# A change to a kernel

A Trainium2 kernel in raw Bass. Each change is traced through the code before it is run; then its result is given, and at the end why.

## The inputs

From the reference program:

~~~python
D_MODEL = 1024
BATCH = 1
SEQ = 512
DEPTH = 1
DEC_BATCH = 8
DEC_SEQ = 8
PAST_LEN = 1024
PAGE_SIZE = 128
POOL_WIDTH = D_MODEL // 2
POOL_WINDOWS = (2, 4, 8, 16)
POOL_GROUPS = len(POOL_WINDOWS)
POOL_GROUP_WIDTH = POOL_WIDTH // POOL_GROUPS
POOL_STATE = max(POOL_WINDOWS) - 1
HEAD_DIM = 64
N_HEADS = (D_MODEL - POOL_WIDTH) // HEAD_DIM
N_KV = 2
REP = N_HEADS // N_KV
NSA_WIDTH = N_HEADS * HEAD_DIM
KV_WIDTH = N_KV * HEAD_DIM
L_CMP = 32
STRIDE = 16
L_SEL = 64
TOP_N = 16
WINDOW = 512
N_BUCKETS = 32
MAX_DIST = 128
D_FF = ((8 * D_MODEL // 3 + 127) // 128) * 128
IN_WIDTH = POOL_WIDTH + NSA_WIDTH + 6 * KV_WIDTH + 3 * N_HEADS
ALPHA = (2.0 * DEPTH) ** 0.25
BETA = (8.0 * DEPTH) ** -0.25
Q_BLOCK = 64
LN_EPS = 1e-5
NEG = -1e30
kernel_name = "hymba_pool_nsa_macaron_decode_step"
~~~

The reference program's inputs, by name, type and shape:

~~~text
x_prompt: float32 [1, 512, 1024]
x_sample: float32 [8, 8, 1024]
c_prompt: float32 [1, 1024]
c_sample: float32 [8, 1024]
cache_k_cmp: float32 [1, 80, 128, 2, 64]
cache_v_cmp: float32 [1, 80, 128, 2, 64]
cache_k_slc: float32 [1, 80, 128, 2, 64]
cache_v_slc: float32 [1, 80, 128, 2, 64]
page_table: int32 [8, 8]
state_k_win: float32 [1, 8, 512, 2, 64]
state_v_win: float32 [1, 8, 512, 2, 64]
state_pool: float32 [1, 8, 15, 512]
w_ada: float32 [1, 1024, 9216]
b_ada: float32 [1, 9216]
ln_gain: float32 [1, 3, 1024]
ln_bias: float32 [1, 3, 1024]
w_ffn1_in: float32 [1, 1024, 5632]
w_ffn1_out: float32 [1, 2816, 1024]
w_ffn2_in: float32 [1, 1024, 5632]
w_ffn2_out: float32 [1, 2816, 1024]
w_in: float32 [1, 1024, 1816]
w_phi_k1: float32 [1, 2048, 64]
w_phi_k2: float32 [1, 64, 64]
w_phi_v1: float32 [1, 2048, 64]
w_phi_v2: float32 [1, 64, 64]
cmp_pos: float32 [1, 32, 64]
w_pool: float32 [1, 4, 128, 128]
pool_scale: float32 [1, 512]
w_out: float32 [1, 1024, 1024]
rel_bias: float32 [8, 32]
~~~

## The kernel

This version passes the check below. Parts that the changes do not touch are left out, as marked.

~~~python
from contextlib import ExitStack
import numpy as np
import concourse.bass as bass
from concourse import mybir
F32 = mybir.dt.float32
F32R = mybir.dt.float32r
I32 = mybir.dt.int32
ALU = mybir.AluOpType
ACT = mybir.ActivationFunctionType
AX = mybir.AxisListType
P = 128
D = 1024
KT = D // P
TP = 512
NB = 8
NI = 8
TS = NB * NI
T = TP + TS
# ... lines 19 to 21 left out
FT = FF // P
NH, NG, REP, DH = 8, 2, 4, 64
PAST, PAGE = 1024, 128
NPG = PAST // PAGE
WIN = 512
LC, STR = 32, 16
CP = (TP - LC) // STR + 1
# ... lines 29 to 39 left out
EOFF = 128
BTW = EOFF + PAST + NI
BWW = EOFF + WIN + NI
WCH = KT * P
OUTK = (8, 7, 7)
# ... lines 45 to 47 left out
CH0, SL0 = {}, {}
_c, _s = 0, [0, 0]
for _n, _k, _a, _b in PHASES:
    CH0[_n], SL0[_n] = _c, tuple(_s)
# ... lines 52 to 58 left out
ACOL = 256
# ... lines 60 to 66 left out
def build(nc, x_prompt, x_sample, c_prompt, c_sample, cache_k_cmp, cache_v_cmp, cache_k_slc, cache_v_slc,
# ... lines 68 to 72 left out
    ds = bass.ds
    with ExitStack() as ctx:
        def sb(name, shape, dt=F32, where=ctx):
            return where.enter_context(nc.sbuf_tensor(name, shape, dt))
        def sem(name):
            return ctx.enter_context(nc.semaphore(name))
        XT = sb("XT", [P, KT, T])
        RAW = sb("RAW", [P, 2, WCH])
        WH = sb("WH", [P, 2, WCH], F32R)
        WL = sb("WL", [P, 2, WCH], F32R)
        AW = sb("AW", [P, 2, WCH])
# ... lines 84 to 87 left out
        IDN = sb("IDN", [P, P])
        ONE = sb("ONE", [P, P])
        IX = sb("IX", [1, NB * NPG], I32)
# ... lines 91 to 103 left out
        AR2N, AR1N = 2 * KT * T, 2 * FT * T
        AR2 = sb("AR2", [P, AR2N])
        AR1 = sb("AR1", [P, AR1N])
        def carve(ar, size, sizes):
            at, out = 0, {}
            for name, n in sizes:
                out[name] = ar[:, at:at + n]
                at += n
            assert at <= size, (at, size)
            return out
# ... lines 114 to 119 left out
        ps = ctx.enter_context(nc.psum_tensor("ps", [P, 8, 512], F32))
        BTD = nc.dram_tensor("bt_dram", [NH, BTW], F32, kind="Internal").ap()
        BWD = nc.dram_tensor("bw_dram", [NH, BWW], F32, kind="Internal").ap()
# ... lines 123 to 125 left out
        chunk_mm = sem("chunk_mm")
# ... lines 127 to 129 left out
        ada_mm = sem("ada_mm")
# ... lines 131 to 139 left out
        ix_in = sem("ix_in")
# ... lines 141 to 171 left out
        def load_chunk(sp, n, slot, parts, inc_before):
            sp.wait_ge(split_done, n + 1)
            for dst, src in parts:
                sp.dma_start(dst, src).then_inc(raw_full[slot], 16)
        DMAS = {"ffn1_in": 1, "ffn1_out": 1, "w_in": 2, "w_out": 3, "ffn2_in": 1, "ffn2_out": 1}
# ... lines 177 to 193 left out
        def product(pe, n, wslot, uslot, k0, nk, RH, RL, first, last, made=None):
# ... lines 195 to 212 left out
        def split_args(ph, j, it=None, per=0):
# ... lines 214 to 216 left out
            first = (slot - CH0[ph]) % 2
            k = (j - first) // 2
            full = landed(ph, slot, k)
            if it is not None:
                n = n + it * per
                full = full + it * (16 * DMAS[ph] * (per // 2))
# ... lines 223 to 330 left out
        def ffn_pe(pe, i):
# ... lines 332 to 346 left out
            def out_body(it, ada):
                for s in range(2):
                    pe.wait_ge(slot_free[s], SL0[b][s] + 1 + it)
                    k0 = 0
# ... lines 351 to 438 left out
        def ffn_sp(sp, i, w1, w2):
# ... lines 440 to 452 left out
            def out_body(it, ada):
                for j in range(6):
                    slot = (CH0[b] + j) % 2
                    c = j % 3
                    k0, nk = sum(OUTK[:c]), OUTK[c]
# ... lines 458 to 468 left out
        def ada_load(sp, n, half):
            sp.wait_ge(ada_mm, n * 2 + (half + 1))
            sp.dma_start(AW[:, half, :].rearrange("p (k n) -> p k n", k=4),
                         wav[:, 4 * half:4 * half + 4, ds(n * ACOL, ACOL)]).then_inc(ada_full[half], 16)
        def ada_part(pe, n, odd, half, pre=None):
            if half == 0:
                pe.wait_ge(ada_s, n + 1)
            if pre is None:
                pe.wait_ge(ada_full[half], (n - ADA_PRE) * 16 + 16)
                src = AW[:, half, :]
            else:
                pe.wait_ge(apre_full[n], 16)
                src = pre[:, half * 4 * ACOL:(half + 1) * 4 * ACOL]
# ... lines 482 to 485 left out
            mm.then_inc(ada_mm, 1)
# ... lines 487 to 492 left out
        def ada_copy(act, n, odd, late):
            act.wait_ge(ada_mm, n * 2 + 4)
            act.wait_ge(ada_sum, n + 1 + late)
            nc.scalar.activation(T2[:, 1, odd * ACOL:(odd + 1) * ACOL], ps[:, 6 + odd, 0:ACOL], ACT.Copy).then_inc(ada_s, 1)
# ... lines 497 to 518 left out
        def ada_evac_out(dve):
            dve.wait_ge(ada_sum, 2 + ADA_PRE + 1 + ADA_IN + ADA_OUT)
            ada_evac(2 * (ADA_PRE + ADA_IN), 5, 0, 2 * ADA_OUT)
            nc.vector.tensor_scalar(ADA[:, SCALE[2]:SCALE[2] + 8, :], ADA[:, SCALE[2]:SCALE[2] + 8, :], 1.0, None, ALU.add)
# ... lines 523 to 531 stand in the diff
        MKC, MVC, MKS, MVS, MKW, MVW, MG = 8, 9, 10, 11, 12, 13, 14
        win_done = sem("win_done")
        nat_t = sem("nat_t")
        nat_a, nat_d = sem("nat_a"), sem("nat_d")
        kv_out = sem("kv_out")
        def win_parts(slot, c0, c1):
            wv = w_in[0].rearrange("(k p) n -> p k n", p=P)
            dst = RAW[:, slot, :].rearrange("p (k n) -> p k n", k=KT)
            return [(dst[:, :, 0:64], wv[:, :, c0]), (dst[:, :, 64:128], wv[:, :, c1])]
        NATG = []
        for t in range(5):
            NATG.append((t, (MKC, MVC, MKS, MVS), NAT[:, t, 0:512]))
            NATG.append((t, (MKW, MVW), NAT[:, t, 512:768]))
        for k, t in enumerate((3, 4)):
            NATG.append((t, (0, 1, 2, 3), NATP[:, k, :]))
# ... lines 547 to 565 stand in the diff
            load_chunk(sp, n0 + 14, slot, [(dst[:, :, 12 * q:12 * q + 12], wv[:, :, 1792 + 12 * q:1804 + 12 * q])
                                           for q in range(2)], None)
            n0 = CH0["w_out"]
            wo = w_out[0]
            def out_load(q, j):
                slot = (n0 + j) % 2
                cols = ds((q + j) * P, P)
                dst = RAW[:, slot, :].rearrange("p (k n) -> p k n", k=KT)
                load_chunk(sp, q + (n0 + j), slot,
                           [(dst[:, 0:4, :], wo[0:512, cols].rearrange("(k p) n -> p k n", p=P))]
                           + [(dst[64 * g:64 * g + 64, 4:8, :],
                               wo[512 + 256 * g:768 + 256 * g, cols].rearrange("(r d) n -> d r n", d=DH)) for g in range(2)],
                           None)
            out_load(0, 0)
            out_load(0, 1)
# ... lines 581 to 602 stand in the diff
                sp.dma_start(AWF[64 * b:64 * b + 64, 1032:1032 + WIN + NI],
                             bass.AP(BWD.tensor, EOFF - 7, [[BWW, NH], [1, NI], [1, WIN + NI]])).then_inc(gs_in, 16)
            sp.wait_ge(kv_out, 16 * KV_STORES)
            sp.wait_ge(rev_done, 2)
            for c, src in enumerate((s_vs[0], s_vw[0, :, WIN - NI:WIN])):
                sp.dma_start(VNW[0:NI, :, c, :], src.rearrange("b i g d -> i b (g d)")).then_inc(vnw_in, 16)
            sp.wait_ge(gd_out, 48)
            with nc.allow_non_contiguous_dma(reason="a few gates"):
                for b in range(2):
                    for c in range(3):
                        sp.dma_start(GR[64 * b:64 * b + 64, :, c:c + 1],
                                     bass.AP(GD.tensor, c * NB * 64 + b * 64, [[1, 64], [128, 4], [1, 1]])).then_inc(gr_in, 16)
            sp.wait_ge(vc_ready, 1)
            with sp.Fori(0, 4) as it:
                sp.wait_ge(sk_t, it * 6 + 6)
                for b in range(2):
                    for j in range(NPG):
                        if j % 4 < 3:
                            key_page(sp, it, b, j)
                    sp.dma_start(KWN[:, b], state_k_win[0, ds(it * 2 + b, 1)].rearrange("a (j p) g d -> p (a j) (g d)", p=P)).then_inc(kwn_full, 16)
            with sp.Fori(1, 4) as it:
# ... lines 624 to 630 stand in the diff
            nc.gpsimd.memset(VCP[:, :], 0.0).then_inc(phi_zero, 1)
            nc.gpsimd.memset(v1["QB"][:, :], 0.0)
            for c in range(3):
                pool.dma_start(GD[c].rearrange("b h i -> h b i"),
                               QT[NH * c:NH * c + NH, MG, TP:T].rearrange("h (b i) -> h b i", b=NB)).then_inc(gd_out, 16)
# ... lines 636 to 640 left out
            for k, (dp, dsm) in enumerate(((p_kc, s_kc), (p_vc, s_vc), (p_ks, s_ks), (p_vs, s_vs), (p_kw, s_kw), (p_vw, s_vw))):
                c = k * P
                if k == 0:
                    pool.wait_ge(nat_a, NA_KV)
                    pool.wait_ge(nat_d, ND_KV)
                pool.dma_start(dp[0, 0].rearrange("(t p) g d -> p t (g d)", p=P), NAT[:, 0:4, c:c + P]).then_inc(kv_out, 16)
                row = dsm[0] if k < 4 else dsm[0, :, WIN - NI:WIN]
                pool.dma_start(row.rearrange("b t g d -> b t (g d)"), NAT[0:TS, 4, c:c + P]).then_inc(kv_out, 16)
            for dst, src in ((s_kw, state_k_win), (s_vw, state_v_win)):
                pool.dma_start(dst[0, :, 0:WIN - NI].rearrange("b t g d -> b (t g d)").rearrange("b (x y) -> b x y", y=1024),
                               src[0, :, NI:WIN].rearrange("b t g d -> b (t g d)").rearrange("b (x y) -> b x y", y=1024)).then_inc(kv_out, 16)
            pool.dma_start(s_pool[0, :, 0:PST - NI], state_pool[0, :, NI:PST]).then_inc(kv_out, 16)
            pool.wait_ge(nat_a, NA_ALL)
            pool.wait_ge(nat_d, ND_ALL)
            pool.dma_start(p_pool[0, 0], NATP[P - PST:P, 0, :]).then_inc(natp_out, 16)
            pool.dma_start(s_pool[0, :, PST - NI:PST], NATP[0:TS, 1, :]).then_inc(natp_out, 16)
# ... lines 657 to 659 left out
            pool.wait_ge(nat_t, 12)
# ... lines 661 to 695 left out
            pool.sem_inc(on_done, 1)
            pool.wait_ge(o_t, 4)
            pool.wait_ge(vnw_in, 32)
            with pool.Fori(0, 4) as it:
# ... lines 700 to 703 left out
                nc.gpsimd.tensor_copy(KTW[:, :, WIN:WIN + NI],
                                      QT[:, MKW, ds(it * 16 + TP, 16)].rearrange("p (b i) -> p b i", b=2)).then_inc(sq_copy, 1)
                pool.wait_ge(sav_done, it + 1)
                for b in range(2):
                    pool.dma_start(VWN[:, b], state_v_win[0, ds(it * 2 + b, 1)].rearrange("a (j p) g d -> p (a j) (g d)", p=P)).then_inc(vwn_full, 16)
                    for j in range(NPG):
                        page = pool.value_load(IX[0:1, ds(it * 16 + (b * NPG + j), 1)], min_val=0, max_val=79)
                        pool.dma_start(VSN[:, b, j, :], cache_v_slc[0, ds(page, 1)].rearrange("a p g d -> (a p) (g d)")).then_inc(vsn_full, 16)
                nc.gpsimd.tensor_copy(VCSS[0:CS], VCN[0:CS, ds(it * 2, 2), :])
                nc.gpsimd.tensor_copy(VNWS[0:NI], VNW[0:NI, ds(it * 2, 2)]).then_inc(sv_copy, 1)
        KV_STORES = 12 + 2 + 1
        NA_KV, ND_KV, NA_ALL, ND_ALL = 5, 5, 6, 6
# ... lines 716 to 721 stand in the diff
                for j in range(2):
                    pe.wait_ge(slot_free[j], SL0[a][j] + 1 + it)
                    product(pe, it * 2 + (CH0[a] + j), (CH0[a] + j) % 2, j, 0, KT, UH, UL, True, True,
                            made=KT if j == 0 else None)
# ... lines 726 to 740 stand in the diff
            pe.wait_ge(pos_in, 16)
            nc.tensor.transpose(ps[:, 5, 0:LP], POSN[0:LP, :], IDN[0:LP, 0:LP]).then_inc(pos_t, 1)
            pe.wait_ge(spn_in, 16)
            for g in range(4):
                mm = nc.tensor.transpose(ps[:, 6, g * 120:g * 120 + 120], SPN[0:120, g * P:(g + 1) * P], IDN[0:120, 0:120])
            mm.then_inc(spn_t, 1)
# ... lines 747 to 766 stand in the diff
                        o = r * P + t * 32
                        mm = nc.tensor.matmul(ps[:, g, o:o + 32], QT[64 * g:64 * g + 64, 4 + r, t * P:(t + 1) * P],
                                              KCP[64 * g:64 * g + 64, 0:32], start=True, stop=True)
            mm.then_inc(cs_mm, 1)
            pe.wait_ge(cp_ready, 1)
            for h in range(NH):
# ... lines 773 to 787 left out
            with pe.Fori(0, REP) as it:
                pe.wait_ge(qs_ready, it + 1)
                def scores(i):
# ... lines 791 to 793 left out
                    nc.tensor.matmul(ps[:, i % 4, 0:n], QS[64 * g:64 * g + 64, t * P:(t + 1) * P],
                                     QT[64 * g:64 * g + 64, (MKS, MKW)[br], 0:n], start=True, stop=True).then_inc(s_mm, 1)
# ... lines 796 to 825 left out
            pe.wait_ge(wpl_in, 16)
# ... lines 827 to 839 left out
            def turn_keys(it):
                pe.wait_ge(ksn_full, it * 256 + 256)
                pe.wait_ge(kwn_full, it * 32 + 32)
                for k in range(6):
                    pe.wait_ge(sk_a, it * 6 + (k + 1))
                    for j in range(4):
                        src = KSN[:, k // 2, 4 * (k % 2) + j, :] if k < 4 else KWN[:, k - 4, j, :]
                        mm = nc.tensor.transpose(ps[:, 4 + k % 2, j * P:(j + 1) * P], src, IDN[:, :])
                    mm.then_inc(sk_t, 1)
            def pair_pe(it, last):
# ... lines 850 to 911 left out
                nc.tensor.transpose(ps[:, 6, 256:384], OW[:, :], IDN[:, :]).then_inc(so_t, 1)
# ... lines 913 to 922 left out
        def attn_act(act):
            a = "w_in"
            def evac(m, s, scale, n):
                act.wait_ge(chunk_mm, n + 3)
                dst = QT[:, ds(m, 1), :].rearrange("p a (h t) -> p (a h) t", h=2)
                nc.scalar.activation(dst, psv(s), ACT.Copy, scale=scale).then_inc(slot_free[s], 1)
            for m0, its, scale in ((0, 2, 1.0), (4, 2, QSC), (8, 3, 1.0)):
                with act.Fori(0, its) as it:
                    for j in range(2):
                        n, slot, full = split_args(a, m0 + j + 1, it, 2)
                        hi(act, n, slot, full)
                        evac(it * 2 + (m0 + j), j, scale, it * 2 + (CH0[a] + m0 + j))
            hi(act, *split_args("w_out", 0))
            act.wait_ge(chunk_mm, CH0[a] + 14 + 3)
# ... lines 937 to 948 stand in the diff
            act.wait_ge(spn_t, 1)
# ... lines 950 to 963 stand in the diff
            act.wait_ge(phi_zero, 1)
            for t in range(4):
                cp = nc.scalar.activation(VCP[32 * t:32 * t + CP, :], ps[0:CP, 2, 0:P], ACT.Copy)
            cp.then_inc(vc_ready, 1)
# ... lines 968 to 976 stand in the diff
            with act.Fori(0, REP) as it:
                for i in range(16):
                    g, t, br = item(i)
                    n = (t + 1) * P
# ... lines 981 to 983 left out
                    if i % 2 == 1:
# ... lines 985 to 988 left out
                        nc.scalar.activation(PT[:, 0, 0:nk], ps[:, 4, 0:nk], ACT.Copy).then_inc(pt_a, 1)
            for r in range(2):
                act.wait_ge(o_t, r + 1)
                nc.scalar.activation(QT[:, 4 + r, 0:TP], ps[:, r, :], ACT.Copy).then_inc(o_a, 1)
# ... lines 993 to 997 left out
            def keys(it):
                act.wait_ge(ss_mm, it + 1)
                for k in range(6):
                    act.wait_ge(sk_t, it * 6 + (k + 7))
                    dst = KTS[:, k // 2, 512 * (k % 2):512 * (k % 2) + 512] if k < 4 else KTW[:, k - 4, 0:512]
                    nc.scalar.activation(dst, ps[:, 4 + k % 2, :], ACT.Copy).then_inc(sk_a, 1)
            def pair_act(it, load, last):
# ... lines 1005 to 1009 left out
                nc.scalar.activation(SPC[0:CS, :], ps[0:CS, 6, 0:P], ACT.Copy).then_inc(spc_ev, 1)
# ... lines 1011 to 1014 left out
                nc.scalar.activation(SPT[:, 0:512], ps[:, 4, :], ACT.Copy).then_inc(sp_a, 1)
# ... lines 1016 to 1021 left out
                nc.scalar.activation(SPT[:, 1024:1536], ps[:, 4, :], ACT.Copy).then_inc(sp_a, 1)
# ... lines 1023 to 1040 left out
            for m in range(KT):
                nc.scalar.activation(UH[:, m, :], QT[:, m, :], ACT.Copy).then_inc(uh_done, 1)
            for j in range(8):
                hi(act, *split_args(*next_chunk("w_out", j)))
        def attn_dve(dve):
            a = "w_in"
# ... lines 1047 to 1072 stand in the diff
            nc.vector.drain()
            dve.wait_ge(cs_mm, 1)
            for g in range(NG):
                nc.vector.tensor_tensor(v1["PCX"][:, g * 512:g * 512 + 512], ps[:, g, :], v1["CB"][:, g * 512:g * 512 + 512], ALU.add)
            nc.vector.drain()
            nc.vector.tensor_reduce(NM8[:, :, :], PCX[:, :, :, :], AX.X, ALU.min)
# ... lines 1079 to 1085 left out
            nc.vector.scalar_tensor_tensor(out=v1["PCX"][:, :], in0=v1["CB"][:, :], scalar=BIG / 10, in1=v1["PCX"][:, :],
                                           op0=ALU.is_lt, op1=ALU.mult).then_inc(cp_ready, 1)
# ... lines 1088 to 1100 left out
            nc.vector.tensor_copy(QS, QT[:, 4, 0:TP]).then_inc(qs_ready, 1)
            with dve.Fori(0, REP) as it:
# ... lines 1103 to 1120 left out
                nc.vector.tensor_copy(QS.unsqueeze(1), QT[:, ds(it + 5, 1), 0:TP]).then_inc(qs_ready, 1)
# ... lines 1122 to 1130 left out
                for g in range(NG):
                    dve.wait_ge(added[g], it + 1)
                    nc.vector.tensor_tensor(TMPO[g], ps[:, 6 + g, :].rearrange("p (c t n) -> p c t n", c=2, t=4),
                                            WGT[:, g].unsqueeze(3).to_broadcast([P, 2, 4, DH]), ALU.mult).then_inc(comb[g], 1)
# ... lines 1135 to 1144 left out
            with dve.Fori(0, 4) as it:
# ... lines 1146 to 1148 left out
                nc.vector.tensor_reduce(NMC, SX[:, XC0:XC0 + CS], AX.X, ALU.min).then_inc(scx, 1)
# ... lines 1150 to 1160 left out
                nc.vector.tensor_reduce(NMW, SX[:, XW0:XC0], AX.X, ALU.min).then_inc(sx_win, 1)
# ... lines 1162 to 1182 left out
                nc.vector.tensor_reduce(NMS, SX[:, 0:PAST + NI], AX.X, ALU.min).then_inc(sx_slc, 1)
                dve.wait_ge(sp_t, it * 4 + 2)
                nc.vector.tensor_copy(SPT[:, 512:1024], ps[:, 5, :]).then_inc(sp_d, 1)
                dve.wait_ge(sp_t, it * 4 + 4)
                nc.vector.tensor_copy(SPT[0:NI, 1536:1792], ps[0:NI, 5, 0:256]).then_inc(sp_d, 1)
# ... lines 1188 to 1200 left out
                nc.vector.tensor_tensor(OW[:, 0:DH], OW[:, 0:DH], SO[:, 2], ALU.add).then_inc(ow_ready, 1)
                nc.vector.drain()
            for m in range(KT):
                dve.wait_ge(uh_done, KT * 2 + m + 1)
                nc.vector.tensor_tensor(UL[:, m, :], QT[:, m, :], UH[:, m, :].bitcast(F32), ALU.subtract).then_inc(u_split, 1)
            nc.vector.memset(RS[:, :], 0.0)
            nc.vector.drain()
            dve.wait_ge(ln_out, KT)
            for j in range(8):
                n, slot, _f = split_args(*next_chunk("w_out", j))
                lo(dve, n, slot)
# ... lines 1212 to 1225 stand in the diff
        KSN = v3["KSN"].rearrange("p (b j n) -> p b j n", b=2, j=NPG)
        KWN = v3["KWN"].rearrange("p (b j n) -> p b j n", b=2, j=4)
        VWN = v3["VWN"].rearrange("p (b j n) -> p b j n", b=2, j=4)
        KTS = v3["KTS"].rearrange("p (b t) -> p b t", b=2)
        KTW = v3["KTW"].rearrange("p (b t) -> p b t", b=2)
        base4 = PAST + NI + WIN + NI + 2 * PAST + 4 * WIN
        v4 = carve(AR2[:, base4:AR2N], AR2N - base4, [("X", 4 * 512), ("PT", 2 * 512)])
# ... lines 1233 to 1235 left out
        VCN = v1["VCN"].rearrange("p (b n) -> p b n", b=NB)
        KCS, KCP, VCP = v1["KCS"], v1["KCP"], v1["VCP"]
        GN = v1["GN"].rearrange("p (c h t) -> p c h t", c=3, h=NH)
        GR = v1["GR"][:, 0:12].rearrange("p (a c) -> p a c", a=4)
        QB = v1["QB"].rearrange("p (b n) -> p b n", b=NB)
        WPL = v1["WPL"].rearrange("p (g n) -> p g n", g=4)
        PX = v1["PX"]
        G = v1["G"].rearrange("p (h n) -> p h n", h=NH)
        CB = v1["CB"].rearrange("p (h t c) -> p h t c", h=NH, t=4)
        PTC = v1["CB"].rearrange("p (h n) -> p h n", h=NH)
        PCX = v1["PCX"].rearrange("p (h t c) -> p h t c", h=NH, t=4)
# ... lines 1247 to 1256 stand in the diff
        WGT = MU[:, 32:48].rearrange("p (g c t) -> p g c t", g=2, c=2)
        NM8 = MU[:, 48:80].rearrange("p (h t) -> p h t", h=NH)
        SUMC = MU[:, 80:112].rearrange("p (h t) -> p h t", h=NH)
        WC = MU[:, 112:144].rearrange("p (h t) -> p h t", h=NH)
        BV = MU[:, 144:146]
        TMPO = [v.rearrange("p (c t n) -> p c t n", c=2, t=4) for v in (T2[:, 0, 0:512], RS[:, 0:512])]
        GD = nc.dram_tensor("gate_dram", [3, NB, NH, NI], F32, kind="Internal").ap()
        phi_zero = sem("phi_zero")
        phi_full = sem("phi_full")
        phi2_full = sem("phi2_full")
        pos_in = sem("pos_in")
# ... lines 1268 to 1274 stand in the diff
        pconv = sem("pconv")
# ... lines 1276 to 1282 stand in the diff
        spn_in, spn_t, exs_ready = sem("spn_in"), sem("spn_t"), sem("exs_ready")
        pooled = sem("pooled")
        wpl_in = sem("wpl_in")
        pm_mm, pm_done = sem("pm_mm"), sem("pm_done")
        cs_mm, cx_ready, cp_ready, ct2_ready = sem("cs_mm"), sem("cx_ready"), sem("cp_ready"), sem("ct2_ready")
# ... lines 1288 to 1295 stand in the diff
        VCSS = v5["VCSS"].rearrange("p (b n) -> p b n", b=2)
        VNWS = v5["VNWS"].rearrange("p (b c n) -> p b c n", b=2, c=2)
        SO = v5["SO"].rearrange("p (c n) -> p c n", c=3)
        XW0, XC0 = PAST + NI, PAST + NI + WIN + NI
# ... lines 1300 to 1321 left out
        sx_win, sx_slc = sem("sx_win"), sem("sx_slc")
        sp_slc, sp_win = sem("sp_slc"), sem("sp_win")
        sp_t, sp_a, sp_d = sem("sp_t"), sem("sp_a"), sem("sp_d")
        sav_done, so_comb = sem("sav_done"), sem("so_comb")
# ... lines 1326 to 1344 stand in the diff
                for g in range(NG):
# ... lines 1346 to 1363 stand in the diff
                for g in range(NG):
                    mm = nc.tensor.matmul(ps[64 * g:64 * g + 64, 4 + kv, 0:NB * CS], WPHI[:, kv, l, :],
                                          KT8[:, g, :, l:l + 8 * (CS - 1) + 1:8], start=(l == 0), stop=(l == LP - 1))
            mm.then_inc(conv_done, 1)
        def prompt_blocks(eng, kv):
            for g in range(NG):
                for q in range(2):
                    src = QT[64 * g:64 * g + 64, MKC + kv, :]
                    src = bass.AP(src.tensor, src.offset + q, [list(src.ap[0]), [2, LP], [STR, CP]])
                    dst = PM[64 * q:64 * q + 64, kv, g, :, 0:CP]
                    if kv:
                        nc.scalar.activation(dst, src, ACT.Copy)
                    else:
                        nc.vector.tensor_copy(dst, src)
            for g in range(NG):
                if kv:
                    nc.scalar.activation(PM[:, kv, g, :, CP], ps[:, 5, 0:LP], ACT.Copy).then_inc(pm_ready, 1)
# ... lines 1381 to 1403 stand in the diff
        def key_pages_act(act, it):
            for b in range(2):
                for j in range(3, NPG, 4):
                    key_page(act, it, b, j)
        def compress_gelu(act, kv):
            act.wait_ge(pconv, kv + 1)
            act.wait_ge(conv_done, kv + 1)
# ... lines 1411 to 1415 left out
            nc.scalar.activation(HG[:, NB * CS:NB * CS + CP], ps[:, 6 + kv, 0:CP], ACT.Gelu_apprx_tanh,
                                 bias=BV[:, kv:kv + 1]).then_inc(hg_ready, 1)
        block = ctx.enter_context(nc.Block())
        @block.sync
        def _(sp):
            sp.dma_start(CN[0:1, :], c_prompt).then_inc(c_in, 16)
            sp.dma_start(CN[1:NC, :], c_sample).then_inc(c_in, 16)
            for at, src in ((PV_BADA, b_ada[0].rearrange("(t p) -> t p", p=P)),
# ... lines 1424 to 1426 left out
                sp.dma_start(PVN[at:at + src.shape[0], :], src).then_inc(vec_in, 16)
            for t in range(4):
                sp.dma_start(XN[:, t, :], x_prompt[0, t * P:(t + 1) * P, :]).then_inc(x_in, 16)
            sp.dma_start(XN[0:TS, 4, :], x_sample.rearrange("b t n -> (b t) n")).then_inc(x_in, 16)
            sp.dma_start(TAB[0:NH, :], rel_bias).then_inc(tab_in, 16)
            sp.dma_start(IX[:, :], page_table.rearrange("(a b) n -> a (b n)", a=1)).then_inc(ix_in, 16)
# ... lines 1433 to 1439 left out
            for t in range(5):
                sp.wait_ge(y_a, t + 1)
                sp.wait_ge(y_d, t + 1)
                dst = y_p[0, t * P:(t + 1) * P, :] if t < 4 else y_s.rearrange("b t n -> (b t) n")
                sp.dma_start(dst, YN[0:P if t < 4 else TS, t % 2, :]).then_inc(y_out[t % 2], 16)
# ... lines 1445 to 1448 left out
        def _(pool):
# ... lines 1450 to 1492 left out
            pool.dma_start(BTD, BT[0:NH, :]).then_inc(bt_out, 16)
            pool.dma_start(BWD, BW[0:NH, :]).then_inc(bt_out, 16)
            for g in range(2):
                pool.sem_inc(added[g], 1)
# ... lines 1497 to 1500 left out
        def _(act):
            act.sem_inc(kt_a, 2)
            act.sem_inc(ada_s, 2)
            act.sem_inc(sk_a, 2)
            act.sem_inc(so_a, 1)
# ... lines 1506 to 1509 left out
            nc.scalar.activation(CT[:, :, 0:NC], ps[:, 6, 0:KT * NC].rearrange("p (k c) -> p k c", c=NC),
                                 ACT.Copy).then_inc(ct_ready, 1)
            for f in range(KT):
# ... lines 1513 to 1515 left out
                nc.scalar.activation(XT[:, f, TP:T], ps[:, 2 * s + 1, 0:TS], ACT.Copy).then_inc(slot_free[s], 1)
# ... lines 1517 to 1530 left out
            for t in range(5):
# ... lines 1532 to 1534 left out
                    act.wait_ge(y_out[s], 16 * (t // 2))
                nc.scalar.activation(YN[0:n, s, 0:512], ps[0:n, 2 * s, :], ACT.Copy).then_inc(y_a, 1)
        @block.tensor
        def _(pe):
            pe.sem_inc(chunk_mm, 2)
# ... lines 1540 to 1546 stand in the diff
            pe.sem_inc(sk_t, 6)
            pe.sem_inc(ss_mm, 1)
            pe.sem_inc(sav_done, 1)
            pe.wait_ge(consts, 1)
            pe.wait_ge(c_silu, 1)
# ... lines 1552 to 1555 left out
            nc.tensor.transpose(ps[:, 4, 0:PV_N], PVN[0:PV_N, :], IDN[0:PV_N, 0:PV_N]).then_inc(pv_t, 1)
            pe.wait_ge(x_in, 80)
            for f in range(KT):
# ... lines 1559 to 1562 left out
                nc.tensor.transpose(ps[:, 2 * s + 1, 0:TS], XN[0:TS, 4, f * P:(f + 1) * P],
                                    IDN[0:TS, 0:TS]).then_inc(x_t, 1)
# ... lines 1565 to 1591 left out
        def _(dve):
            dve.sem_inc(split_done, 2)
            dve.sem_inc(hl_done, 1)
            dve.sem_inc(kt_d, 2)
            dve.sem_inc(x_ready, 4)
            dve.sem_inc(comb[0], 1)
            dve.sem_inc(comb[1], 1)
            dve.sem_inc(sx_slc, 1)
            dve.sem_inc(so_comb, 1)
            dve.sem_inc(slot_free[0], 1)
            dve.sem_inc(slot_free[1], 1)
# ... lines 1603 to 1655 left out
~~~

## The check

Each version is built for the chip and then run in the instruction-level simulator with its race detector on. The run must end, and the outputs must be finite and agree with the reference within bounds. A version can fail by a data race, a semaphore race, a deadlock, NaN or inf, wrong values, a read of memory that it has not written, or a refusal by the build. The simulator fills memory that was never written with NaN and refuses most reads of bytes that still belong to an earlier tile.

## Change 1, to the kernel above

~~~diff
--- before.py
+++ after.py
@@ -523,9 +523,11 @@
             nc.vector.tensor_scalar(ADA[:, GATE[2]:GATE[2] + 8, :], ADA[:, GATE[2]:GATE[2] + 8, :], 0.5, None, ALU.mult)
             nc.vector.drain()
             ada_fold(2)
-        v1 = carve(AR1, AR1N, [("QT", 15 * T), ("NAT", 5 * 768), ("VCN", NB * P), ("KCS", 512), ("KCP", 32), ("VCP", P),
-                               ("GN", 96), ("GR", 16), ("QB", 512), ("WPL", 512), ("PX", 1584),
-                               ("G", 4096), ("CB", 1024), ("PCX", 1024), ("ONAT", 2048)])
+        S1 = [("QT", 15 * T), ("NAT", 5 * 768), ("VCN", NB * P), ("KCS", 512), ("KCP", 32), ("VCP", P),
+              ("GN", 96), ("QB", 512), ("WPL", 512), ("PX", 1584),
+              ("G", 4096), ("CB", 1024), ("PCX", 1024), ("ONAT", 2048), ("GR", 16)]
+        v1 = carve(AR1, AR1N, S1)
+        oG = sum(n for _k, n in S1[:10])
         QT = v1["QT"].rearrange("p (m t) -> p m t", m=15)
         NAT = v1["NAT"].rearrange("p (t n) -> p t n", t=5)
         NATP = v1["PX"][:, 0:1024].rearrange("p (t n) -> p t n", t=2)
@@ -547,19 +549,29 @@
         def attn_sp(sp):
             a = "w_in"
             n0 = CH0[a]
+            def columns(it, at, j, c0, c1, b):
+                load_chunk(sp, it * 2 + (n0 + at + j), (n0 + j) % 2, win_parts((n0 + j) % 2, ds(c0, 64), ds(c1, 64)), None)
+                if b is not None:
+                    sp.wait_ge(chunk_mm, 2 + CH0["w_in"])
+                    for p in range(4 * j, 4 * j + 4):
+                        page_load(sp, 1, b, p, vpg_sp)
+            sp.wait_ge(ada_mm, 2 + 72)
+            for kv, w1 in enumerate((w_phi_k1, w_phi_v1)):
+                sp.dma_start(WPHI[:, kv], w1[0].rearrange("(l p) h -> p l h", p=P)).then_inc(phi_full, 16)
+            sp.wait_ge(ix_in, 16)
             with sp.Fori(0, 2) as it:
                 for j in range(2):
                     c = (it * 2 + j) * P
-                    load_chunk(sp, it * 2 + (n0 + j), (n0 + j) % 2, win_parts((n0 + j) % 2, ds(c, 64), ds(c + 64, 64)), None)
+                    columns(it, 0, j, c, c + 64, it + 2)
             with sp.Fori(0, 2) as it:
                 for j in range(2):
                     c = (it * 2 + j) * 64 + 512
-                    load_chunk(sp, it * 2 + (n0 + 4 + j), (n0 + j) % 2,
-                               win_parts((n0 + j) % 2, ds(c, 64), ds(c + 256, 64)), None)
-            with sp.Fori(0, 3) as it:
-                for j in range(2):
-                    c = (it * 2 + j) * P + 1024
-                    load_chunk(sp, it * 2 + (n0 + 8 + j), (n0 + j) % 2, win_parts((n0 + j) % 2, ds(c, 64), ds(c + 64, 64)), None)
+                    columns(it, 4, j, c, c + 256, it + 4)
+            for it0, it1, b in ((0, 2, 6), (2, 3, None)):
+                with sp.Fori(it0, it1) as it:
+                    for j in range(2):
+                        c = (it * 2 + j) * P + 1024
+                        columns(it, 8, j, c, c + 64, None if b is None else it + b)
             wv = w_in[0].rearrange("(k p) n -> p k n", p=P)
             slot = n0 % 2
             dst = RAW[:, slot, :].rearrange("p (k n) -> p k n", k=KT)
@@ -581,22 +593,17 @@
             sp.wait_ge(win_done, 15)
             sp.dma_start(POSN[0:LP, :], cmp_pos[0].rearrange("(l q) d -> l (q d)", q=2)).then_inc(pos_in, 16)
             sp.dma_start(SPN[0:NB * PST, :], state_pool[0].rearrange("b t n -> (b t) n")).then_inc(spn_in, 16)
-            for kv, w1 in enumerate((w_phi_k1, w_phi_v1)):
-                sp.dma_start(WPHI[:, kv], w1[0].rearrange("(l p) h -> p l h", p=P)).then_inc(phi_full, 16)
             sp.wait_ge(phi_zero, 1)
             for W2, src in ((W2K, w_phi_k2), (W2V, w_phi_v2)):
                 for g in range(2):
                     sp.dma_start(W2[64 * g:64 * g + 64, 64 * g:64 * g + 64], src[0]).then_inc(phi2_full, 16)
-            sp.wait_ge(ix_in, 16)
-            page_loads(sp, cache_k_cmp, 0)
-            page_loads(sp, cache_v_cmp, 1)
-            sp.wait_ge(ada_mm, 2 + 72)
+            sp.wait_ge(pconv, 2)
+            sp.dma_start(WPL[:, :, :], w_pool[0].rearrange("g p n -> p g n")).then_inc(wpl_in, 16)
+            sp.wait_ge(kt_t, 16)
             sp.wait_ge(bt_out, 32)
-            sp.dma_start(GS[:, :, :], bass.AP(BTD.tensor, 1, [[1, P], [BTW, 4], [1, 512]])).then_inc(gs_in, 16)
-            sp.dma_start(WPL[:, :, :], w_pool[0].rearrange("g p n -> p g n")).then_inc(wpl_in, 16)
-            sp.wait_ge(kt_t, 4 + 16)
-            sp.dma_start(GS1[:, :, :], bass.AP(BTD.tensor, 1 + 4 * BTW, [[1, P], [BTW, 4], [1, 512]])).then_inc(gs1_in, 16)
-            sp.wait_ge(rev_done, 1)
+            for h in (0, 4):
+                sp.dma_start(GS[:, h:h + 4, :], bass.AP(BTD.tensor, 1 + h * BTW, [[1, P], [BTW, 4], [1, 512]])).then_inc(gs_in, 16)
+            sp.wait_ge(conv_done, 2)
             for b in range(2):
                 sp.dma_start(AWF[64 * b:64 * b + 64, 0:PAST + NI],
                              bass.AP(BTD.tensor, EOFF - 7, [[BTW, NH], [1, NI], [1, PAST + NI]])).then_inc(gs_in, 16)
@@ -624,7 +631,14 @@
                 for j in range(2):
                     out_load(it * 2, j)
         def attn_pool(pool):
+            pool.wait_ge(ix_in, 16)
+            pool.wait_ge(chunk_mm, 2 + CH0["w_in"])
+            for kv, nb in ((0, NB), (1, 2)):
+                with pool.Fori(0, nb) as it:
+                    for j in range(NPG):
+                        page_load(pool, kv, it, j, (kpg_full, vpg_full)[kv])
             pool.wait_ge(win_done, 15)
+            pool.wait_ge(kt_t, 8)
             nc.gpsimd.memset(v2["W2K"][:, :], 0.0)
             nc.gpsimd.memset(v2["W2V"][:, :], 0.0)
             nc.gpsimd.memset(KCP[:, :], 0.0)
@@ -716,6 +730,27 @@
         def final_waits(sp):
             sp.wait_ge(kv_out, 16 * KV_STORES)
             sp.wait_ge(natp_out, 32)
+        def nat_pe(pe, k0, k1):
+            for k in range(k0, k1):
+                t, tiles, dst = NATG[k]
+                n = P if t < 4 else TS
+                if k >= 4:
+                    pe.wait_ge((nat_a, nat_d)[k % 2], (k - 4) // 2 + 1)
+                for q, m in enumerate(tiles):
+                    mm = nc.tensor.transpose(ps[0:n, k % 4, q * P:(q + 1) * P], QT[:, m, t * P:t * P + n], IDN[:, :])
+                mm.then_inc(nat_t, 1)
+        def nat_act(act, k0, k1):
+            for k in range(k0, k1, 2):
+                t, tiles, dst = NATG[k]
+                n = P if t < 4 else TS
+                act.wait_ge(nat_t, k + 1)
+                nc.scalar.activation(dst[0:n], ps[0:n, k % 4, 0:len(tiles) * P], ACT.Copy).then_inc(nat_a, 1)
+        def nat_dve(dve, k0, k1):
+            for k in range(k0 + 1, k1, 2):
+                t, tiles, dst = NATG[k]
+                n = P if t < 4 else TS
+                dve.wait_ge(nat_t, k + 1)
+                nc.vector.tensor_copy(dst[0:n], ps[0:n, k % 4, 0:len(tiles) * P]).then_inc(nat_d, 1)
         def attn_pe(pe):
             a = "w_in"
             with pe.Fori(0, 7) as it:
@@ -726,15 +761,12 @@
             pe.wait_ge(slot_free[0], SL0[a][0] + 8)
             product(pe, CH0[a] + 14, CH0[a] % 2, 0, 0, KT, UH, UL, True, True)
             pe.wait_ge(win_done, 15)
-            for k, (t, tiles, dst) in enumerate(NATG):
-                n = P if t < 4 else TS
-                if k >= 4:
-                    pe.wait_ge((nat_a, nat_d)[k % 2], (k - 4) // 2 + 1)
-                for q, m in enumerate(tiles):
-                    mm = nc.tensor.transpose(ps[0:n, k % 4, q * P:(q + 1) * P], QT[:, m, t * P:t * P + n], IDN[:, :])
-                mm.then_inc(nat_t, 1)
-            pe.wait_ge(nat_a, NA_ALL)
-            pe.wait_ge(nat_d, ND_ALL)
+            turn_pages(pe, 0)
+            pe.wait_ge(kt_a, 10)
+            pe.wait_ge(kt_d, 10)
+            nat_pe(pe, 0, 10)
+            pe.wait_ge(nat_a, NA_KV)
+            pe.wait_ge(nat_d, ND_KV)
             for t in range(4):
                 mm = nc.tensor.transpose(ps[:, 4, t * 32:t * 32 + 24], QT[0:24, MG, t * P:(t + 1) * P], IDN[0:24, 0:24])
             mm.then_inc(gn_t, 1)
@@ -747,20 +779,24 @@
             pe.wait_ge(gn_ready, 1)
             pe.wait_ge(exs_ready, 1)
             pe.wait_ge(phi_full, 32)
+            conv_pe(pe, 0)
             prompt_conv(pe, 0)
-            compress_pe(pe, 0)
             prompt_conv(pe, 1)
+            turn_pages(pe, 1)
             pe.wait_ge(phi2_full, 64)
             pe.wait_ge(hg_ready, 1)
             nc.tensor.matmul(ps[:, 4, 0:NB * CS], W2K[:, :], HG[:, 0:NB * CS], start=True, stop=True)
             nc.tensor.matmul(ps[:, 6, 0:CP], W2K[:, :], HG[:, NB * CS:NB * CS + CP], start=True, stop=True).then_inc(cmp2, 1)
-            compress_pe(pe, 1)
+            conv_pe(pe, 1)
+            nat_pe(pe, 10, 12)
             pe.wait_ge(hg_ready, 2)
             for b in range(NB):
                 nc.tensor.matmul(ps[0:CS, b // 4, (b % 4) * P:(b % 4 + 1) * P], HG[:, b * CS:(b + 1) * CS], W2V[:, :],
                                  start=True, stop=True)
             nc.tensor.matmul(ps[0:CP, 2, 0:P], HG[:, NB * CS:NB * CS + CP], W2V[:, :], start=True, stop=True).then_inc(cmp2, 1)
             pe.wait_ge(vc_ready, 1)
+            pe.wait_ge(nat_a, NA_ALL)
+            pe.wait_ge(nat_d, ND_ALL)
             for g in range(NG):
                 for r in range(REP):
                     for t in range(4):
@@ -937,12 +973,8 @@
             nc.scalar.activation(tok2(QT[0:24, MG, :]), ps[0:24, 0:2, 0:HT], ACT.Sigmoid).then_inc(slot_free[0], 1)
             act.drain()
             act.sem_inc(win_done, 15)
-            for k, (t, tiles, dst) in enumerate(NATG):
-                if k % 2 == 0:
-                    n = P if t < 4 else TS
-                    act.wait_ge(nat_t, k + 1)
-                    nc.scalar.activation(dst[0:n], ps[0:n, k % 4, 0:len(tiles) * P], ACT.Copy).then_inc(nat_a, 1)
-            act.wait_ge(ix_in, 16)
+            compress_evac(act, 0, 0)
+            nat_act(act, 0, 10)
             act.wait_ge(gn_t, 1)
             nc.scalar.activation(GN.rearrange("p c h t -> p (c h) t"),
                                  ps[:, 4, 0:P].rearrange("p (t n) -> p n t", t=4)[:, 0:24, :], ACT.Copy).then_inc(gn_ready, 1)
@@ -950,14 +982,12 @@
             nc.scalar.activation(EXS.rearrange("p g b t -> p (g b t)"), ps[:, 6, 0:480], ACT.Copy).then_inc(exs_ready, 1)
             act.wait_ge(pm_ready, 2)
             prompt_blocks(act, 1)
-            for b in range(4):
-                page_loads_act(act, cache_k_cmp, 0, b, 0)
-            compress_evac(act, 0, 0)
             compress_gelu(act, 0)
             compress_evac(act, 1, 0)
+            act.wait_ge(gs_in, 32)
+            nc.scalar.activation(G[:, 0:4, :], GS[:, 0:4, ::-1], ACT.Copy).then_inc(rev_done, 1)
             compress_gelu(act, 1)
-            act.wait_ge(gs_in, 16)
-            nc.scalar.activation(G[:, 0:4, :], GS[:, :, ::-1], ACT.Copy).then_inc(rev_done, 1)
+            nat_act(act, 10, 12)
             act.wait_ge(cmp2, 2)
             for b in range(2):
                 nc.scalar.activation(VCN[0:CS, 4 * b:4 * b + 4, :], ps[0:CS, b, :].rearrange("p (b n) -> p b n", b=4), ACT.Copy)
@@ -968,9 +998,10 @@
             act.wait_ge(cx_ready, 1)
             nc.scalar.activation(PCX[:, :, :, :].rearrange("p h t c -> p (h t c)"),
                                  PCX[:, :, :, :].rearrange("p h t c -> p (h t c)"), ACT.Exp).then_inc(ct2_ready, 1)
-            act.wait_ge(gs_in, 80)
+            act.wait_ge(gs_in, 96)
             nc.scalar.activation(SBI[:, :], AWF[:, 0:PAST + NI][:, ::-1], ACT.Copy)
             nc.scalar.activation(WBI[:, :], AWF[:, 1032:1032 + WIN + NI][:, ::-1], ACT.Copy).then_inc(rev_done, 1)
+            act.wait_ge(ix_in, 16)
             key_pages_act(act, 0)
             act.wait_ge(cpt, 1)
             nc.scalar.activation(PTC[:, 0:4, :].rearrange("p h n -> p (h n)"), ps[:, 2, :], ACT.Copy).then_inc(cpt_a, 1)
@@ -1047,26 +1078,23 @@
             for j in range(15):
                 n, slot, _f = split_args(*next_chunk(a, j))
                 lo(dve, n, slot)
-            for k, (t, tiles, dst) in enumerate(NATG):
-                if k % 2 == 1:
-                    n = P if t < 4 else TS
-                    dve.wait_ge(nat_t, k + 1)
-                    nc.vector.tensor_copy(dst[0:n], ps[0:n, k % 4, 0:len(tiles) * P]).then_inc(nat_d, 1)
+            dve.wait_ge(win_done, 15)
+            compress_evac(dve, 0, 1)
+            nat_dve(dve, 0, 10)
             dve.wait_ge(win_done, 15)
             dve.wait_ge(pos_t, 1)
             prompt_blocks(dve, 0)
-            compress_evac(dve, 0, 1)
+            compress_evac(dve, 1, 1)
+            dve.wait_ge(gs_in, 32)
+            nc.vector.tensor_copy(G[:, 4:8, :], GS[:, 4:8, ::-1])
             dve.wait_ge(cmp2, 1)
             dve.wait_ge(phi_zero, 1)
             nc.vector.tensor_copy(KCS[:, 0:NB * CS], ps[:, 4, 0:NB * CS])
             nc.vector.tensor_copy(KCP[:, 0:CP], ps[:, 6, 0:CP]).then_inc(kc_ready, 1)
-            compress_evac(dve, 1, 1)
-            dve.wait_ge(conv_done, 2)
-            dve.wait_ge(gs1_in, 16)
-            nc.vector.tensor_copy(G[:, 4:8, :], GS1[:, :, ::-1])
+            nat_dve(dve, 10, 12)
+            dve.wait_ge(rev_done, 1)
             nc.vector.memset(v1["CB"][:, :], BIG)
             nc.vector.drain()
-            dve.wait_ge(rev_done, 1)
             for t in range(4):
                 n, m0 = 8 * t + 7, 384 - P * t + 31
                 nc.vector.tensor_copy(CB[:, :, t, 0:n], G[:, :, m0:m0 + STR * (n - 1) + 1:STR])
@@ -1212,14 +1240,14 @@
                 residual(dve, j, j % 2, 1, CH0["w_out"] + j + 3)
             nc.vector.drain()
             dve.sem_inc(sum_ready, 1)
-        v2 = carve(AR2, AR2N, [("WPHI", 2 * (LC // 2) * DH), ("W2K", P), ("W2V", P), ("PM", 4 * (LC // 2) * 32),
-                               ("POSN", P), ("HG", 536), ("PG", 4 * PAST)])
+        v2 = carve(AR2, AR2N, [("KT8", NB * PAST), ("W2K", P), ("W2V", P), ("POSN", P), ("HG", 536)])
         LP = LC // 2
-        WPHI = v2["WPHI"].rearrange("p (v l n) -> p v l n", v=2, l=LP)
-        PM = v2["PM"].rearrange("p (v g l n) -> p v g l n", v=2, g=NG, l=LP)
-        PG = v2["PG"].rearrange("p (s j n) -> p s j n", s=4, j=NPG // 2)
+        KT8 = v2["KT8"].rearrange("p (g b t) -> p g b t", g=NG, b=NB)
         W2K, W2V, POSN, HG = (v2[k] for k in ("W2K", "W2V", "POSN", "HG"))
-        GS1 = v2["PG"][:, 0:2048].rearrange("p (h n) -> p h n", h=4)
+        WPHI = AW[:, :, :].rearrange("p v (l n) -> p v l n", l=LP)
+        PG = AR1[:, 15 * T:15 * T + 2 * NB * PAST].rearrange("p (s j n) -> p s j n", s=2 * NB, j=NPG // 2)
+        oPM = 15 * T + NB * PAST - 4 * LP * 32
+        PM = AR1[:, oPM:oPM + 4 * LP * 32].rearrange("p (v g l n) -> p v g l n", v=2, g=NG, l=LP)
         v3 = carve(AR2, AR2N, [("SBI", PAST + NI), ("WBI", WIN + NI), ("KSN", 2 * PAST), ("KWN", 2 * WIN), ("VWN", 2 * WIN),
                                ("KTS", 2 * (PAST + NI)), ("KTW", 2 * (WIN + NI))])
         SBI, WBI = v3["SBI"], v3["WBI"]
@@ -1247,10 +1275,9 @@
         ONAT = v1["ONAT"].rearrange("p (t n) -> p t n", t=4)
         SPN = T2[:, 1, 0:512]
         EXS = T2[:, 0, 0:480].rearrange("p (g b t) -> p g b t", g=4, b=NB)
-        o8 = AR1N - 256 - 4 * 2048
-        KT8 = AR1[:, o8:o8 + 8192].rearrange("p (g b t) -> p g b t", g=NG, b=NB)
+        oGS = oG + NH * 512
+        GS = AR1[:, oGS:oGS + NH * 512].rearrange("p (h n) -> p h n", h=NH)
         AWF = AW[:, :, :].rearrange("p s n -> p (s n)")
-        GS = AWF.rearrange("p (h n) -> p h n", h=4)
         VNW = AWF.rearrange("p (b c n) -> p b c n", b=NB, c=2)
         NMX = MU[:, 0:16]
         SUM = MU[:, 16:32].rearrange("p (g c t) -> p g c t", g=2, c=2)
@@ -1268,7 +1295,7 @@
         pos_t = sem("pos_t")
         pm_ready = sem("pm_ready")
         natp_out = sem("natp_out")
-        pg_full = [sem(f"pg_full{s}") for s in range(4)]
+        kpg_full, vpg_full, vpg_sp = sem("kpg_full"), sem("vpg_full"), sem("vpg_sp")
         kt_t = sem("kt_t")
         kt_a, kt_d = sem("kt_a"), sem("kt_d")
         conv_done = sem("conv_done")
@@ -1276,7 +1303,7 @@
         hg_ready = sem("hg_ready")
         cmp2 = sem("cmp2")
         kc_ready, vc_ready = sem("kc_ready"), sem("vc_ready")
-        gs_in, gs1_in = sem("gs_in"), sem("gs1_in")
+        gs_in = sem("gs_in")
         rev_done = sem("rev_done")
         cb_ready = sem("cb_ready")
         gn_t, gn_ready = sem("gn_t"), sem("gn_ready")
@@ -1288,8 +1315,7 @@
         cpt, cpt_a, cpt_d = sem("cpt"), sem("cpt_a"), sem("cpt_d")
         ocm = sem("ocm")
         on_init = sem("on_init")
-        off5 = 15 * T + 5 * 768 + NB * P + 512 + 32 + P + 96 + 16 + 512 + 512 + 1584
-        v5 = carve(AR1[:, off5:AR1N], 8192, [("SX", PAST + NI + WIN + NI + P), ("SPT", 14 * P), ("BD", PAST), ("VSN", 2 * PAST), ("KCSS", P),
+        v5 = carve(AR1[:, oG:AR1N], 8192, [("SX", PAST + NI + WIN + NI + P), ("SPT", 14 * P), ("BD", PAST), ("VSN", 2 * PAST), ("KCSS", P),
                                              ("VCSS", 2 * P), ("VNWS", 4 * P), ("QBS", P), ("SPC", P), ("SO", 192), ("OW", P)])
         SX, SPT, BD, KCSS, QBS, SPC, OW = (v5[k] for k in ("SX", "SPT", "BD", "KCSS", "QBS", "SPC", "OW"))
         VSN = v5["VSN"].rearrange("p (b j n) -> p b j n", b=2, j=NPG)
@@ -1326,19 +1352,11 @@
         ow_ready, so_t, so_a = sem("ow_ready"), sem("so_t"), sem("so_a")
         def item(i):
             return i % 2, i // 4, (i // 2) % 2
-        def page_load(eng, pool_in, kv, b, first, j):
-            page = eng.value_load(IX[0:1, ds((first + b) * NPG + j, 1)], min_val=0, max_val=79)
-            eng.dma_start(PG[64 * (j % 2):64 * (j % 2) + 64, b, j // 2, :],
-                          pool_in[0, ds(page, 1)].rearrange("a (t q) g d -> (a t) (q g d)", q=2)).then_inc(pg_full[b], 16)
-        def page_loads(sp, pool_in, kv):
-            with sp.Fori(0, 2) as it:
-                for b in range(4):
-                    sp.wait_ge(kt_t, it * 4 + (8 * kv + b + 1))
-                    for j in range(0, NPG, 2):
-                        page_load(sp, pool_in, kv, b, it * 4, j)
-        def page_loads_act(act, pool_in, kv, b, first):
-            for j in range(1, NPG, 2):
-                page_load(act, pool_in, kv, b, first, j)
+        def page_load(eng, kv, b, j, full):
+            page = eng.value_load(IX[0:1, ds(b * NPG + j, 1)], min_val=0, max_val=79)
+            eng.dma_start(PG[64 * (j % 2):64 * (j % 2) + 64, ds(b + NB * kv, 1), j // 2, :],
+                          (cache_k_cmp, cache_v_cmp)[kv][0, ds(page, 1)].rearrange("a (t q) g d -> (a t) (q g d)", q=2)
+                          ).then_inc(full, 16)
         def prompt_conv(pe, kv):
             pe.wait_ge(pm_ready, 2 * kv + 2)
             for l in range(LP):
@@ -1346,18 +1364,22 @@
                     mm = nc.tensor.matmul(ps[64 * g:64 * g + 64, 6 + kv, 0:32], WPHI[:, kv, l, :], PM[:, kv, g, l, :],
                                           start=(l == 0), stop=(l == LP - 1))
             mm.then_inc(pconv, 1)
-        def compress_pe(pe, kv):
-            with pe.Fori(0, 2) as it:
-                for b in range(4):
-                    n = it * 4 + (8 * kv + b)
-                    pe.wait_ge(kt_a, n + 1)
-                    pe.wait_ge(kt_d, n + 1)
-                    pe.wait_ge(pg_full[b], it * 128 + (256 * kv + 128))
-                    for q in range(2):
-                        for j in range(4):
-                            mm = nc.tensor.transpose(ps[:, 2 * (b % 2) + q, j * P:(j + 1) * P], PG[:, b, j, q * P:(q + 1) * P],
-                                                     IDN[:, :])
-                    mm.then_inc(kt_t, 1)
+        def turn_pages(pe, kv):
+            if kv == 0:
+                pe.wait_ge(kpg_full, 16 * NB * NPG)
+            else:
+                pe.wait_ge(vpg_full, 16 * 2 * NPG)
+                pe.wait_ge(vpg_sp, 16 * (NB - 2) * NPG)
+            for b in range(NB):
+                n = 8 * kv + b
+                pe.wait_ge(kt_a, n + 1)
+                pe.wait_ge(kt_d, n + 1)
+                for q in range(2):
+                    for j in range(4):
+                        mm = nc.tensor.transpose(ps[:, 2 * (b % 2) + q, j * P:(j + 1) * P], PG[:, n, j, q * P:(q + 1) * P],
+                                                 IDN[:, :])
+                mm.then_inc(kt_t, 1)
+        def conv_pe(pe, kv):
             pe.wait_ge(kt_a, 8 * kv + 10)
             pe.wait_ge(kt_d, 8 * kv + 10)
             for l in range(LP):
@@ -1381,23 +1403,17 @@
                 else:
                     nc.vector.tensor_copy(PM[:, kv, g, :, CP], ps[:, 5, 0:LP]).then_inc(pm_ready, 1)
         def compress_evac(eng, kv, q):
-            for half in range(2):
-                for b in range(4):
-                    n = 8 * kv + 4 * half + b
-                    eng.wait_ge(kt_t, n + 5)
-                    if kv:
-                        eng.wait_ge(conv_done, 1)
-                    for g in range(NG):
-                        dst = KT8[64 * q:64 * q + 64, g, 4 * half + b, :]
-                        src = ps[64 * g:64 * g + 64, 2 * (b % 2) + q, :]
-                        if q == 0:
-                            ev = nc.scalar.activation(dst, src, ACT.Copy)
-                        else:
-                            ev = nc.vector.tensor_copy(dst, src)
-                    ev.then_inc((kt_a, kt_d)[q], 1)
-                    if q == 0 and n + 4 < 16:
-                        m = n + 4
-                        page_loads_act(eng, (cache_k_cmp, cache_v_cmp)[m // 8], m // 8, b, m % 8 - b)
+            for b in range(NB):
+                eng.wait_ge(kt_t, 8 * kv + b + 1)
+                if kv:
+                    eng.wait_ge(conv_done, 1)
+                for g in range(NG):
+                    dst, src = KT8[64 * q:64 * q + 64, g, b, :], ps[64 * g:64 * g + 64, 2 * (b % 2) + q, :]
+                    if q == 0:
+                        ev = nc.scalar.activation(dst, src, ACT.Copy)
+                    else:
+                        ev = nc.vector.tensor_copy(dst, src)
+                ev.then_inc((kt_a, kt_d)[q], 1)
         def key_page(eng, it, b, j):
             page = eng.value_load(IX[0:1, ds(it * 16 + (b * NPG + j), 1)], min_val=0, max_val=79)
             eng.dma_start(KSN[:, b, j, :], cache_k_slc[0, ds(page, 1)].rearrange("a p g d -> (a p) (g d)")).then_inc(ksn_full, 16)
@@ -1540,7 +1556,6 @@
             pe.sem_inc(ada_mm, 2)
             pe.sem_inc(ada_sum, 2)
             pe.sem_inc(sq_used, 2)
-            pe.sem_inc(kt_t, 4)
             pe.sem_inc(s_mm, 1)
             pe.sem_inc(t_done, 4)
             pe.sem_inc(av_done, 2)
~~~

### Trace

1. Hunks in order.
 - S1 reorders AR1: GR last, oG is the sum of ten entries.
 - attn_sp: `columns` interleaves V page loads (SP, `vpg_sp`); WPHI loads move up behind `ada_mm`; GS becomes two DMAs on `gs_in`; AWF loads wait `conv_done` 2.
 - attn_pool: K pages and two batches of V pages, then a `kt_t` 8 wait.
 - nat_pe, nat_act and nat_dve split NATG into 0..9 and 10..11.
 - attn_pe, attn_act and attn_dve are reordered (banks 0-7; kt_*, nat_*, conv_done, hg_ready).
 - KT8 moves to AR2; WPHI to AW; PG, PM and GS to AR1.
 - Semaphores are swapped, v5 starts at oG, `page_load`, `turn_pages`, `conv_pe` and `compress_evac` are rewritten, and the `kt_t` initial 4 goes.

2. Space. FF is 2816, so AR1N = 2·22·576 = 25344 and AR2N = 9216. S1: QT 8640, NAT to 12480, VCN 13504, KCS 14016, KCP 14048, VCP 14176, GN 14272, QB 14784, WPL 15296, PX 16880 (= oG), G 20976, CB 22000, PCX 23024, ONAT 25072, GR 25088. v2: 8192+128+128+128+536 = 9112. PG spans 8640..25024, PM 14784..16832, GS 20976..25072. v5 ends at 25072, where GR begins. All fit.

3. Who still owns AR1 when pages land? Pool and SP both wait `chunk_mm` at `2 + CH0["w_in"]`, which with the initial 2 means every ffn1 chunk has been multiplied. QT ends at 8640, below PG. This closes as far as the printed lines reach.

4. Page counts. Pool K: 8·8·16 = 1024 = `16 * NB * NPG`. Pool V: batches 0 and 1, 256. SP V: batches 2,3 then 4,5 then 6,7, with pages 0-3 at j=0 and 4-7 at j=1, so 48·16 = 768 = `16 * (NB - 2) * NPG`. All waits are for full totals, on separate semaphores. Closed.

5. Are pages overwritten before being turned? NAT, GN and PM writers follow `compress_evac(…, 0, …)`, which waits `kt_t` up to 8. QB, KCP and VCP memsets follow `pool.wait_ge(kt_t, 8)`. GS waits `kt_t` 16, and G follows GS. WPL over PM waits `pconv` 2. NATP (15296..16320) over PM is written after `nat_t` 11 and 12, which PE issues after both prompt_conv calls; the Trainium skill states that matmuls complete in program order. Closed.

6. KT8 over the old projection operands in AR2: ACT evacuates after its own drain and `win_done`, and DVE has the new `win_done` wait. Refill for V waits `conv_done` 1. WPHI in AW: loaded after `ada_mm` 74, replaced by AWF after `conv_done` 2, and conv_pe(1) is the last reader. The placing of the final ada parts relative to the first w_in split is in lines left out; no claim rests on it.

7. `gs_in`. SP issues GS twice (32), then waits `conv_done` 2 and issues four AWF DMAs on the same semaphore (96). ACT and DVE wait for 32. Before, AWF waited `rev_done` 1, which proved that ACT had passed its GS wait. Does `conv_done` 2 prove that? conv_pe(1) needs kt_a and kt_d of 18, satisfied by compress_evac(1), which stands in front of both `gs_in` waits. So AWF increments are not ordered behind the 32. The Trainium skill says DMA completion is not FIFO per issuing engine, so the 32 could include AWF shares. This is a possible semaphore race. In practice the 32 long fp32 convolution matmuls stand between, so GS probably lands first.

8. PSUM, first half. turn_pages(0) uses banks 0-3 with kt_a/kt_d n+1 (initial 2): b=0 needs 1, b=2 needs 3, b=7 needs 8. nat_pe(0,10) follows kt_a and kt_d at 10. Gate transposes in bank 4 follow NA_KV and ND_KV of 5. conv_pe(0) in bank 4 follows `gn_ready`; prompt_conv in 6 follows `exs_ready`. Bank 5 pos is read by DVE, then by ACT behind `pm_ready` 2, and conv_pe(1) follows pm_ready 4. Closed.

9. PSUM, second half. PE runs nat_pe(10,12): k=10 has t=3, four tiles, bank 10%4 = 2, columns 0..511; k=11 uses bank 3. Their waits are `nat_a` 4 and `nat_d` 4, and conv_pe(1) already waited kt_a and kt_d of 18, so banks 2 and 3 are free to write. Who frees them again? The evacuation of k=10 is ACT's `nat_act(act, 10, 12)`, reading `ps[0:128, 2, 0:512]`.

10. The next PE lines are `pe.wait_ge(hg_ready, 2)`, eight matmuls into banks 0 and 1, then `nc.tensor.matmul(ps[0:CP, 2, 0:P], …)`, 31 partitions of bank 2. `hg_ready` 2 comes from `compress_gelu(act, 1)`, and on ACT that stands before `nat_act(act, 10, 12)`. So `hg_ready` 2 says nothing about the bank 2 read. `pe.wait_ge(nat_a, NA_ALL)` comes only after `vc_ready`, behind the bank 2 matmul. In the earlier code NA_ALL and ND_ALL were waited right after all twelve transposes.

11. Could another edge order them? ACT waits `cmp2` 2 only after nat_act, which orders its later copies and not this read. DVE's k=11 read is in bank 3, untouched by the matmuls. Thus PE's write and ACT's read share bank 2, quadrant 0, and overlapping bytes 0..127 with no edge. ACT's copy starts just after the gelu while PE needs only eight small matmuls first, so they are close in time; the Trainium skill makes such an overlap a PSUM collision.

12. Weighing: the bank 2 conflict is unordered on every schedule and overlaps the same bytes. The `gs_in` overlap is the second candidate, with a separation in time that probably hides it from values though perhaps not from the detector. The forecast is a data race on PSUM bank 2 between the W2V prompt matmul and the k=10 evacuation.

Verdict before the run: it fails with a data race (chance of passing: 6 in 100).

### Result

The version failed with a semaphore race.

~~~text
SemaphoreRace: SP (I-1088) increments semaphore 179:gs_in from 32 to 48 and is not ordered after DVE (I-7650)'s wait for it >= 32, which can be met by SP (I-1085) (incremented it to 16), SP (I-1086) (incremented it to 32) and also by SP (I-1086) (incremented it to 32) and this update: on hardware the wait may pass after either.
~~~

## Trying a fix

Step 7 found this fault: SP's I-1088 is the first AWF load, raising `gs_in` from 32 to 48; DVE's I-7650 waits for the two GS loads, I-1085 and I-1086. AWF needs its own semaphore. Steps 9 to 11 name a second fault, on bank 2, mended too.

~~~diff
--- before.py
+++ after.py
@@ -607,7 +607,7 @@
             for b in range(2):
                 sp.dma_start(AWF[64 * b:64 * b + 64, 0:PAST + NI],
-                             bass.AP(BTD.tensor, EOFF - 7, [[BTW, NH], [1, NI], [1, PAST + NI]])).then_inc(gs_in, 16)
+                             bass.AP(BTD.tensor, EOFF - 7, [[BTW, NH], [1, NI], [1, PAST + NI]])).then_inc(awf_in, 16)
                 sp.dma_start(AWF[64 * b:64 * b + 64, 1032:1032 + WIN + NI],
-                             bass.AP(BWD.tensor, EOFF - 7, [[BWW, NH], [1, NI], [1, WIN + NI]])).then_inc(gs_in, 16)
+                             bass.AP(BWD.tensor, EOFF - 7, [[BWW, NH], [1, NI], [1, WIN + NI]])).then_inc(awf_in, 16)
             sp.wait_ge(kv_out, 16 * KV_STORES)
             sp.wait_ge(rev_done, 2)
@@ -791,4 +791,6 @@
             nat_pe(pe, 10, 12)
             pe.wait_ge(hg_ready, 2)
+            pe.wait_ge(nat_a, NA_ALL)
+            pe.wait_ge(nat_d, ND_ALL)
             for b in range(NB):
                 nc.tensor.matmul(ps[0:CS, b // 4, (b % 4) * P:(b % 4 + 1) * P], HG[:, b * CS:(b + 1) * CS], W2V[:, :],
@@ -796,6 +798,4 @@
             nc.tensor.matmul(ps[0:CP, 2, 0:P], HG[:, NB * CS:NB * CS + CP], W2V[:, :], start=True, stop=True).then_inc(cmp2, 1)
             pe.wait_ge(vc_ready, 1)
-            pe.wait_ge(nat_a, NA_ALL)
-            pe.wait_ge(nat_d, ND_ALL)
             for g in range(NG):
                 for r in range(REP):
@@ -999,5 +999,5 @@
             nc.scalar.activation(PCX[:, :, :, :].rearrange("p h t c -> p (h t c)"),
                                  PCX[:, :, :, :].rearrange("p h t c -> p (h t c)"), ACT.Exp).then_inc(ct2_ready, 1)
-            act.wait_ge(gs_in, 96)
+            act.wait_ge(awf_in, 64)
             nc.scalar.activation(SBI[:, :], AWF[:, 0:PAST + NI][:, ::-1], ACT.Copy)
             nc.scalar.activation(WBI[:, :], AWF[:, 1032:1032 + WIN + NI][:, ::-1], ACT.Copy).then_inc(rev_done, 1)
@@ -1304,5 +1304,5 @@
         cmp2 = sem("cmp2")
         kc_ready, vc_ready = sem("kc_ready"), sem("vc_ready")
-        gs_in = sem("gs_in")
+        gs_in, awf_in = sem("gs_in"), sem("awf_in")
         rev_done = sem("rev_done")
         cb_ready = sem("cb_ready")
~~~

`gs_in` now ends at 32, the count both readers await, and four AWF loads bring `awf_in` to 64. The earlier `nat_a` and `nat_d` waits order the bank 2 copy before the W2V matmul. No cycle appears: both evacuations need only `nat_t`, `cmp2` 1, `gs_in` and earlier work, not `cmp2` 2. The remaining risk is a hidden fault in the moved buffers or in left-out lines. Chance of passing: 80 in 100.

The patched version passed the check.

The pass confirms that no `AWF` increment races with the `gs_in` waits now; the patched version was not run on a chip. The patch cures the fault. "AWF needs its own semaphore" is too strong: a wait in front of the loads that proves both readers past would also do, and so would SP's own wait for `gs_in` 32 there, which orders the `AWF` increments after the two that the readers count. The moved waits also hold the matmuls into banks 0 and 1, giving up that overlap; no run tested them alone.

## Why change 1 failed

The rule for DMA increments such as these under a `>=` wait: an increment that the wait does not count must be ordered after that wait or after the increments it counts.

Before the change, `sp.wait_ge(rev_done, 1)` held the `AWF` loads behind ACT's wait, and DVE used its own `gs1_in`.

On a chip (not run), the Trainium skill's DMA page lets shares of later DMAs fill the count, so `G` could read unlanded `GS`, although the convolution makes that unlikely.

The trace in hindsight. Step 7 reached the real fault and its arithmetic is right. Step 12 went wrong: it set the fault second because of "a separation in time that probably hides it from values though perhaps not from the detector". The check includes semaphore races and judges ordering edges. With the edge shown missing in step 7, elapsed time was no defence.

The printed order also favoured this fault. `compress_gelu(act, 1)`, which the bank 2 matmul must wait for through `hg_ready` 2, itself waits `conv_done` 2 and stands behind ACT's `gs_in` wait, while SP needs `conv_done` 2 alone before its `AWF` loads.

The bank 2 conflict of steps 9 to 11 holds by the code, except that the overlap which step 11 calls bytes 0..127 is columns 0..127, that is bytes 0..511. No run reported it: the first stopped on the other fault, and in the patched version `NA_ALL` and `ND_ALL` are waited before the matmuls that write banks 0 to 2.

Step 2 has a slip as well: the entries of v5 sum to 8016, so it ends at 24896, and 25072 is only the limit that the size 8192 given to `carve` allows; its conclusion that all fit stands.

To carry over. When a change replaces the wait that held later DMA increments behind a semaphore's consumer, check that the new wait still proves that every consumer has passed, or that the increments which the consumers count have all arrived. If it proves neither, count the missing edge as a semaphore race, however far apart the events lie in time.
